# A change to a kernel

A Trainium2 kernel in Tile. Each change is traced through the code before it is run; then its result is given, and at the end why.

## The inputs

From the reference program:

~~~python
D_MODEL = 1024
BATCH = 1
SEQ = 128
DEPTH = 2
DEC_BATCH = 1
DEC_SEQ = 1024
PAST_LEN = 128
GRID_W = 64
EPS = 1e-6
D_CONV = 512
CONV_K = 31
NA_HEADS = 8
HEAD_DIM = 64
D_ATT = NA_HEADS * HEAD_DIM
NA_ROWS = 8
NA_COLS = 16
NA_QCB = 16
NA_KCB = NA_QCB + NA_COLS
ATT_SCALE = HEAD_DIM ** -0.5
Q_BLOCK = 128
D_IN_EVEN = 3 * D_CONV + 4 * D_ATT
SPLITS_EVEN = (D_CONV, 2 * D_CONV, 3 * D_CONV, 3 * D_CONV + D_ATT, 3 * D_CONV + 2 * D_ATT, 3 * D_CONV + 3 * D_ATT)
D_POOL = D_MODEL
POOL_WINDOWS = (2, 4, 8, 16)
POOL_GROUPS = 4
POOL_GD = D_POOL // POOL_GROUPS
kernel_name = 'hybrid_conv_natten_pool_diffusion_step'
_drawn_inputs = setup_inputs
def setup_inputs(seed: int = 0) -> dict:
    key = jax.random.key(seed)
    ks = jax.random.split(key, 32)
    def nrm(k, shape, s):
        return jax.random.normal(k, shape, jnp.float32) * s
    d = D_MODEL
    return {
        'x_prompt': nrm(ks[0], (BATCH, SEQ, d), 1.0),
        'x_sample': nrm(ks[1], (DEC_BATCH, DEC_SEQ, d), 1.0),
        'cache_k_0': nrm(ks[2], (DEC_BATCH, PAST_LEN, NA_HEADS, HEAD_DIM), 1.0),
        'cache_v_0': nrm(ks[3], (DEC_BATCH, PAST_LEN, NA_HEADS, HEAD_DIM), 1.0),
        'c': nrm(ks[4], (DEC_BATCH, d), 1.0),
        'c_ctx': nrm(ks[5], (d,), 1.0),
        'norm_g_0': 1.0 + nrm(ks[6], (d,), 0.02),
        'w_ada_0': nrm(ks[7], (d, 3 * d), 0.5 * d ** -0.5),
        'b_ada_0': nrm(ks[8], (3 * d,), 0.02),
        'w_in_0': nrm(ks[9], (d, D_IN_EVEN), d ** -0.5),
        'conv_w_0': nrm(ks[10], (CONV_K, D_CONV), CONV_K ** -0.5),
        'conv_b_0': nrm(ks[11], (D_CONV,), 0.01),
        'conv_ln_g_0': 1.0 + nrm(ks[12], (D_CONV,), 0.02),
        'conv_ln_b_0': nrm(ks[13], (D_CONV,), 0.01),
        'q_norm_0': 1.0 + nrm(ks[14], (HEAD_DIM,), 0.02),
        'k_norm_0': 1.0 + nrm(ks[15], (HEAD_DIM,), 0.02),
        'rpb_0': nrm(ks[16], (NA_HEADS, 2 * NA_ROWS - 1, 2 * NA_COLS - 1), 0.1),
        'w_out_0': nrm(ks[17], (D_CONV + D_ATT, d), (D_CONV + D_ATT) ** -0.5),
        'norm_g_1': 1.0 + nrm(ks[18], (d,), 0.02),
        'w_ada_1': nrm(ks[19], (d, 3 * d), 0.5 * d ** -0.5),
        'b_ada_1': nrm(ks[20], (3 * d,), 0.02),
        'w_in_1': nrm(ks[21], (d, 2 * D_POOL), d ** -0.5),
        'pool_w_1': nrm(ks[22], (POOL_GROUPS, POOL_GD, POOL_GD), POOL_GD ** -0.5),
        'pool_scale_1': 1.0 + nrm(ks[23], (D_POOL,), 0.02),
        'w_out_1': nrm(ks[24], (D_POOL, d), D_POOL ** -0.5),
    }
def setup_inputs(seed=0):
    import zlib
    import numpy as np
    out = dict(_drawn_inputs(seed))
    spreads = {}
    factors = {'cache_k_0': 7.048,
     'cache_v_0': 5.5,
     'norm_g_0': 2.836,
     'conv_b_0': 8.0,
     'conv_ln_g_0': 8.0,
     'conv_ln_b_0': 38.186,
     'q_norm_0': 8.0,
     'k_norm_0': 3.024,
     'rpb_0': 200.0,
     'norm_g_1': 8.0,
     'b_ada_1': 4.28,
     'pool_scale_1': 68.002}
    for name, (base, spread) in spreads.items():
        noise = np.random.default_rng([zlib.crc32(name.encode()), seed]).standard_normal(out[name].shape)
        drawn = base * np.exp(spread * noise) if base else spread * noise
        out[name] = jnp.asarray(drawn.astype(out[name].dtype))
    for name, factor in factors.items():
        out[name] = (out[name] * factor).astype(out[name].dtype)
    return out
~~~

## The kernel

This version passes the check below. Parts that the changes do not touch are left out, as marked.

~~~python
from collections import deque
from contextlib import ExitStack
import numpy as np
import concourse.bass as bass
import concourse.tile as tile
from concourse import mybir
from concourse.masks import make_identity
F32 = mybir.dt.float32
F32R = mybir.dt.float32r
AF = mybir.ActivationFunctionType
ALU = mybir.AluOpType
AX = mybir.AxisListType
P = 128
EPS = 1e-6
NEG = -1e30
D = 1024
G = 384
SLOT = 1536
WUNIT = 1024
V_C, V_CC, V_NG, V_BA, V_CB, V_LG, V_LB, V_PS, V_QN, V_KN = 0, 8, (16, 48), (24, 56), 80, 84, 88, 92, 100, 101
CB = (0, 8, 24, 32)
JT = (0, 1, 1, 2)
RS = ((0, 0, 0, 0, 0, 1, 2, 3), (4, 5, 6, 7, 8, 8, 8, 8))
DR0 = ((7, 6, 5, 4, 3, 3, 3, 3), (3, 3, 3, 3, 3, 2, 1, 0))
def body(tc, A, O):
    nc = tc.nc
    with ExitStack() as ctx:
        const = ctx.enter_context(tc.tile_pool(name="const", bufs=1))
        wp = ctx.enter_context(tc.tile_pool(name="wp", bufs=2))
        arena = ctx.enter_context(tc.tile_pool(name="arena", bufs=1))
        tmpp = ctx.enter_context(tc.tile_pool(name="tmpp", bufs=5))
        smp = ctx.enter_context(tc.tile_pool(name="smp", bufs=8))
        psp = ctx.enter_context(tc.tile_pool(name="psp", bufs=1, space=bass.MemoryType.PSUM))
        _body(tc, nc, A, O, const, wp, arena, tmpp, smp, psp)
def _body(tc, nc, A, O, const, wp, arena, tmpp, smp, psp):
    ve, se, gp, te, sy = nc.vector, nc.scalar, nc.gpsimd, nc.tensor, nc.sync
    uid = [0]
    def nm(s):
        uid[0] += 1
        return f"{s}_{uid[0]}"
    def slot(i, dtype=F32, name="s"):
        return arena.tile([P, SLOT], dtype, tag=f"S{i}", bufs=1, name=nm(name))
    def bank(tag):
        return psp.tile([P, 512], F32, tag=tag, bufs={"mm": 4, "tp": 2, "cv": 2}[tag], name=nm(tag))
    def tmp(name="t"):
        return tmpp.tile([P, 512], F32, tag="t", name=nm(name))
    def small(n=16, name="sm"):
        t = smp.tile([P, 16], F32, tag="sm", name=nm(name))
        return t[:, :n]
    def gr_tile(dtype=F32):
        return const.tile([P, 2048], dtype, tag="gr", name=nm("gr"))
    gr = gr_tile()
    def gtile(i):
        return gr[:, i * 512 : (i + 1) * 512]
    def f(ap):
        return ap.bitcast(F32)
    ident = const.tile([P, P], F32, name="ident")
    make_identity(nc, ident)
    mhalf = const.tile([P, 16], F32, name="mhalf")
    gp.memset(mhalf, -0.5)
    corr = {}
    for w in (2, 4, 8, 16):
        t = const.tile([P, w], F32, name=f"corr{w}")
        for i in range(w // 2):
            gp.memset(t[:, i : i + 1], float(w) / (w // 2 + i))
        for i in range(w // 2 - 1):
            gp.memset(t[:, w // 2 + i : w // 2 + i + 1], float(w) / (w - 1 - i))
        corr[w] = t
    rows = tmp("rows")
    for r0, src, n in (
        (V_C, A["c"][0], 8), (V_CC, A["c_ctx"], 8), (V_NG[0], A["norm_g_0"], 8), (V_BA[0], A["b_ada_0"], 24),
    ):
        (se if r0 == V_CC else sy).dma_start(rows[r0 : r0 + n, :P], src.rearrange("(r p) -> r p", p=P))
    XS = (12, 13, 14, 15, 17, 19, 20, 12, 13)
    def x_src(t):
        return A["x_prompt"][0] if t == 8 else A["x_sample"][0, t * P : (t + 1) * P, :]
    xt = {}
    def load_x(t):
        xt[t] = slot(XS[t], name="x")[:, :D]
        last["x"] = sy.dma_start(xt[t], x_src(t)).ins
    def rstd_of(ss, n, scale, width=1):
        r = small(width, "rstd")
        gp.tensor_scalar(r, ss, scale, EPS, ALU.mult, ALU.add)
        gp.tensor_tensor(r, r, mhalf[:, :width], ALU.pow)
        return r
    normal = set()
    def norm_x(t):
        if t in normal:
            return
        normal.add(t)
        if t not in xt:
            load_x(t)
        ss = small(1, "ss")
        se.activation(slot(18, name="junk")[:, :D], xt[t], AF.Square, accum_out=ss)
        r = rstd_of(ss, D, 1.0 / D)
        ve.tensor_scalar(xt[t], xt[t], r, None, ALU.mult)
    last = {}
    for t in range(3):
        load_x(t)
    NV, NV0 = 102, 48
    V = const.tile([P, NV], F32, name="V")
    vps = bank("tp")
    te.transpose(out=vps[:, :NV0], in_=rows[:NV0, :P], identity=ident[:NV0, :NV0])
    ve.tensor_copy(V[:, :NV0], vps[:, :NV0])
    th0 = small(16, "thc")
    se.activation(th0, V[:, :16], AF.Tanh, scale=0.5)
    cu = small(16, "cu")
    ve.scalar_tensor_tensor(cu, th0, 1.0, V[:, :16], ALU.add, ALU.mult)
    sc = const.tile([P, 8, 2], F32, name="sc")
    ve.tensor_scalar(sc.rearrange("p k c -> p c k"), cu.rearrange("p (c k) -> p c k", c=2), 0.5, None, ALU.mult)
    vq = const.tile([P, 12], F32, name="vq")
    qn8, lgh, lbh = vq[:, 0:1], vq[:, 1:5], vq[:, 5:9]
    kn = V[:, V_KN : V_KN + 1]
    convw = const.tile([P, 4, 32], F32, name="convw")
    rows2, cwn = tmp("rows2"), tmp("cwn")
    knb = const.tile([P, 64], F32, name="knb")
    late = [
        (rows2[r0 - NV0 : r0 - NV0 + n, :P], src.rearrange("(r p) -> r p", p=P))
        for r0, src, n in (
            (V_CB, A["conv_b_0"], 4), (V_NG[1], A["norm_g_1"], 8), (V_BA[1], A["b_ada_1"], 24),
            (V_LG, A["conv_ln_g_0"], 4), (V_LB, A["conv_ln_b_0"], 4), (V_PS, A["pool_scale_1"], 8),
        )
    ]
    for r0, src in ((V_QN, A["q_norm_0"]), (V_KN, A["k_norm_0"])):
        late.append((
            rows2[r0 - NV0 : r0 - NV0 + 1, :P].rearrange("o (a d) -> o a d", a=2),
            src.unsqueeze(0).unsqueeze(0).broadcast_to([1, 2, 64]),
        ))
    late.append((knb, A["k_norm_0"].unsqueeze(0).broadcast_to([P, 64])))
    late.append((cwn[:31, :], A["conv_w_0"]))
    def late_vectors():
        ps = bank("tp")
        te.transpose(out=ps[:, : NV - NV0], in_=rows2[: NV - NV0, :P], identity=ident[: NV - NV0, : NV - NV0])
        ve.tensor_copy(V[:, NV0:], ps[:, : NV - NV0])
        ve.tensor_scalar(qn8, V[:, V_QN : V_QN + 1], 0.125, None, ALU.mult)
        ve.tensor_scalar(lgh, V[:, V_LG : V_LG + 4], 0.5, None, ALU.mult)
        ve.tensor_scalar(lbh, V[:, V_LB : V_LB + 4], 0.5, None, ALU.mult)
        ps = bank("tp")
        for c in range(4):
            te.transpose(out=ps[:, c * 32 : c * 32 + 31], in_=cwn[:31, c * P : (c + 1) * P], identity=ident[:31, :31])
        ve.tensor_scalar(convw[:, :, :31], ps[:, :P].rearrange("p (c k) -> p c k", c=4)[:, :, :31], 0.5, None, ALU.mult)
    def split(raw, n=WUNIT, c=256):
        hi = wp.tile([P, WUNIT], F32R, tag="whi", bufs=4, name=nm("whi"))
        lo = wp.tile([P, WUNIT], F32R, tag="wlo", bufs=4, name=nm("wlo"))
        se.copy(hi[:, :n], raw[:, :n])
        ve.tensor_tensor(lo[:, :n], raw[:, :n], f(hi[:, :n]), ALU.subtract)
        return hi.rearrange("p (k c) -> p k c", c=c), lo.rearrange("p (k c) -> p k c", c=c)
    def load_raw0(c, u):
        wi = A["w_in_0"]
        mem = slot((18, 20)[c], name="raw")[:, :WUNIT] if u else None
        return load_raw([wi[:, c * P : (c + 1) * P], wi[:, 512 + c * P : 512 + (c + 1) * P]], (4 * u,), mem)[0]
    def load_raw(srcs, at=None, mem=None):
        raws = []
        if srcs and srcs[0].shape[1] == 512:
            for k0 in range(0, srcs[0].shape[0] // P, 2):
                raw = wp.tile([P, WUNIT], F32, tag="raw", bufs=2, name=nm("raw"))
# ... lines 157 to 160 left out
        for k0 in at or range(0, nk, 4):
            n = min(4, nk - k0)
            raw = mem if mem is not None else wp.tile([P, WUNIT], F32, tag="raw", bufs=2, name=nm("raw"))
# ... lines 164 to 172 left out
        return raws
    def wsl(units, part, k, c0, n):
        return units[k // 4][part][:, k % 4, c0 : c0 + n]
    def hsl(hs, part, k, g, a=0, n=G):
        return hs[g][k // 4][part][:, k % 4, a : a + n]
    def chain_ws(out, units, c0, hs, g, nk=8, ks=None):
        for k in ks or range(nk):
            for i, (a, b) in enumerate(((0, 0), (0, 1), (1, 0))):
                te.matmul(out, wsl(units, a, k, c0, P), hsl(hs, b, k, g), start=(k == 0 and i == 0), stop=(k == nk - 1 and i == 2))
    def chain_tok(out, units, hs, t):
        g, a = t // 3, (t % 3) * P
        for k in range(8):
            for i, (p, q) in enumerate(((0, 0), (0, 1), (1, 0))):
                te.matmul(out, hsl(hs, p, k, g, a, P), wsl(units, q, k, 0, 256), start=(k == 0 and i == 0), stop=(k == 7 and i == 2))
    streams, owed = [], [0.0]
    def bg(ns):
        owed[0] += ns
        i = 0
        while owed[0] > 0 and i < len(streams):
            v = next(streams[i], 0)
            if v == 0:
                del streams[i]
            elif v is None:
                i += 1
            else:
                owed[0] -= v
        owed[0] = min(owed[0], 0.0)
    def bg_until(cond):
        while streams and not cond():
            if next(streams[0], 0) == 0:
                del streams[0]
    def dma_later(dst, src):
        with tc.issue_after(last["x"]):
            last["d"] = sy.dma_start(dst, src)
    SH = [const.tile([P, 8, 2], F32, name=f"SH{l}") for l in range(2)]
    SC = [const.tile([P, 8, 2], F32, name=f"SC{l}") for l in range(2)]
    gsc = [tc.dram_tile([2, D], F32, name=f"gsc{l}") for l in range(2)]
    def fin_shift(l, dst, src, k0, n):
        b = V[:, V_BA[l] + k0 : V_BA[l] + k0 + n].unsqueeze(2).broadcast_to([P, n, 2])
        ve.tensor_tensor(dst[:, k0 : k0 + n, :], src, b, ALU.add)
    def fin_scale(l, dst, src, k0, n):
        b = V[:, V_BA[l] + 8 + k0 : V_BA[l] + 8 + k0 + n].unsqueeze(2).broadcast_to([P, n, 2])
        g = V[:, V_NG[l] + k0 : V_NG[l] + k0 + n].unsqueeze(2).broadcast_to([P, n, 2])
        ve.tensor_tensor(dst[:, k0 : k0 + n, :], src, b, ALU.add)
        ve.scalar_tensor_tensor(dst[:, k0 : k0 + n, :], dst[:, k0 : k0 + n, :], 1.0, g, ALU.add, ALU.mult)
    WAS = (0, 1, 4, 5, 2, 3, 6, 7, 8, 9, 10, 11, 16, 21, 22, 23)
    ads = [const.tile([P, P], F32, name=f"ads{i}") for i in range(2)]
    for t in ads:
        gp.memset(t, 0.0)
    for t in range(3):
        norm_x(t)
    first_w, wt = {}, {}
    def load_wada(m):
        for kh in range(2):
            for x in range(2):
                t = slot(WAS[4 * m + 2 * kh + x], name="wada")[:, :D].rearrange("p (k c) -> p k c", c=256)
                c0 = x * D + m * 256
                sy.dma_start(t, A["w_ada_0"][kh * 512 : (kh + 1) * 512, c0 : c0 + 256].rearrange("(k p) c -> p k c", p=P))
                wt[m, kh, x] = t
                if m and late:
                    sy.dma_start(*late.pop(0))
    def load_w0(c, u):
        first_w[c, u] = split(*load_raw0(c, u))
    load_wada(0)
    load_w0(0, 0)
    for t in range(3, 6):
        load_x(t)
    load_w0(1, 0)
    load_wada(1)
    load_wada(2)
    load_w0(0, 1)
    load_w0(1, 1)
    load_wada(3)
    adb = {}
    def ada0_rows(m):
        b = adb[m] = bank("tp")
        for k in range(8):
            for x in range(2):
                for q in range(2):
                    r = 32 * (2 * x + q)
                    te.matmul(
                        b[r : r + 2, :P], sc[:, k, :], wt[m, k // 4, x][:, k % 4, q * P : (q + 1) * P],
                        start=(k == 0), stop=(k == 7), tile_position=(0, r),
                    )
        t = ads[m % 2]
        for r in range(0, P, 32):
            ve.tensor_copy(t[r : r + 2, :], b[r : r + 2, :P])
    def ada0_cols(m):
        adt = adb[m][:, P : 2 * P]
        te.transpose(out=adt[:, :98], in_=ads[m % 2][:98, :], identity=ident[:98, :98])
        av = adt.rearrange("p (x q c) -> p x q c", x=2, q=2)
        fin_shift(0, SH[0], av[:, 0, :, 0:2], 2 * m, 2)
        fin_scale(0, SC[0], av[:, 1, :, 0:2], 2 * m, 2)
    ADS = (14, 15, 17, 16, 12, 13)
    adq = deque()
    def ada_strips(l, col, n, fin):
        st = {}
        def step(k):
            w = slot(ADS[st_i[0] % len(ADS)], name="wad")[:, : 4 * n]
            st_i[0] += 1
            dma_later(w, A[f"w_ada_{l}"][k * P : (k + 1) * P, col : col + 4 * n])
            if k == 0:
                st["b"] = bank("tp")
            for q in range(4):
                r = 32 * q
                te.matmul(
                    st["b"][r : r + 2, :n], sc[:, k, :], w[:, q * n : (q + 1) * n],
                    start=(k == 0), stop=(k == 7), tile_position=(0, r),
                )
            if k == 7:
                fin(st["b"])
        for k in range(8):
            adq.append(lambda k=k: step(k))
    st_i = [0]
    def ada_steps(n=None):
        while adq and n != 0:
            adq.popleft()()
            n = None if n is None else n - 1
    def ada_cols(l, b, c0):
        t = tmp("adr")
# ... lines 293 to 309 left out
    def ada_gate(l, b, n, q0, a0):
        r, hb = tmp("gr"), tmp("gb")
        g0 = 0
        for q in range(q0, 4):
            a = a0 if q == q0 else 0
            p = slice(32 * q, 32 * q + 2)
            src = A[f"b_ada_{l}"][2 * D + g0 : 2 * D + g0 + n - a]
            sy.dma_start(hb[p, a:n], src.unsqueeze(0).broadcast_to([2, n - a]))
            ve.tensor_tensor(r[p, a:n], b[p, a:n], hb[p, a:n], ALU.add)
            ve.tensor_scalar(r[p, a:n], r[p, a:n], 0.5, None, ALU.mult)
            sy.dma_start(gsc[l][:, g0 : g0 + n - a], r[p, a:n])
            g0 += n - a
    def ada_rest():
        def fin11(b):
            ada_cols(1, b, 12)
            ada_gate(1, b, G, 1, P)
        ada_strips(0, 2 * D, 256, lambda b: ada_gate(0, b, 256, 0, 0))
        ada_strips(1, 0, G, lambda b: ada_cols(1, b, 0))
        ada_strips(1, 4 * G, G, fin11)
    def load_gates(l):
        gt = {}
        for c in range(2):
            for hf in range(2):
                gt[c, hf] = gtile(2 * c + hf)
                sy.dma_start(gt[c, hf], gsc[l][c : c + 1, hf * 512 : (hf + 1) * 512].broadcast_to([P, 512]))
        return gt
    def make_h(g, src, l, hs):
        for k in range(8):
            h_chunk(g, src, l, hs, k, "tp" if k % 2 == 0 else "cv")
    def h_chunk(g, src, l, hs, k, tag):
        b = bank(tag)
        for i in range(3):
            te.transpose(out=b[:, i * P : (i + 1) * P], in_=src[i][:, k * P : (k + 1) * P], identity=ident)
        hi, lo = hsl(hs, 0, k, g), hsl(hs, 1, k, g)
        t = tmp("h")
        for a, e, c in ((0, G, 0),) if g < 2 else ((0, 256, 0), (256, G, 1)):
            s, o = SC[l][:, k, c : c + 1], SH[l][:, k, c : c + 1]
            se.activation(t[:, a:e], b[:, a:e], AF.Identity, bias=o, scale=s)
        ve.tensor_copy(hi, t[:, :G])
        (ve if k % 2 else gp).tensor_tensor(lo, t[:, :G], f(hi), ALU.subtract)
    def hslots(ids):
        return [
            tuple(slot(i, F32R, "h").rearrange("p (k t) -> p k t", t=G) for i in ids[2 * kh : 2 * kh + 2]) for kh in range(2)
        ]
    h0 = {}
    def make_h0(g):
        h0[g] = hslots(range(4 * g, 4 * g + 4))
        for t in range(3 * g, 3 * g + 3):
            norm_x(t)
        make_h(g, [xt[t] for t in range(3 * g, 3 * g + 3)], 0, h0)
    def first_chains():
        bs = {(0, 0): (bank("mm"), bank("mm")), (1, 0): (bank("mm"), bank("mm")), (0, 1): (bank("cv"), bank("cv"))}
        def C(k, which=((0, 0), (1, 0), (0, 1))):
            for x, g in which:
                w = [first_w[x, 0], first_w[x, 1]]
                for i in range(2):
                    chain_ws(bs[x, g][i][:, :G], w, i * P, h0, g, ks=(k,))
        def T(k, g):
            h_chunk(g, [xt[t] for t in range(3 * g, 3 * g + 3)], 0, h0, k, "tp")
        h0[0] = hslots(range(4))
        ada0_rows(0)
        ada0_cols(0)
        T(0, 0)
        T(1, 0)
        for k in range(2):
            C(k, ((0, 0),))
        for t in range(3, 6):
            norm_x(t)
        h0[1] = hslots(range(4, 8))
        for k in range(2):
            C(k, ((1, 0),))
        T(0, 1)
        T(1, 1)
        ada0_rows(1)
        for k in range(2):
            C(k, ((0, 1),))
        ada0_cols(1)
        for k in (2, 3):
            for g in range(2):
                T(k, g)
        for m in (2, 3):
            ada0_rows(m)
            C(2 * m - 2)
            ada0_cols(m)
            T(2 * m, 0)
            T(2 * m, 1)
            C(2 * m - 1, ((0, 0), (1, 0)))
            T(2 * m + 1, 0)
            T(2 * m + 1, 1)
            C(2 * m - 1, ((0, 1),))
        for x in bs:
            for k in (6, 7):
                C(k, (x,))
        return bs
    vs = tc.dram_tile([D, 512], F32, name="vscr")
    y0d = tc.dram_tile([9 * P, D], F32, name="y0scr")
    VP = const.tile([P, 512], F32, name="VP")
    US = (21, 22, 23)
    UW = 1198
    PIECES = {0: ((0, G, 0),), 1: ((G, G, 0),), 2: ((2 * G, 256, 0), (1024 + 15, P, 256))}
    zc, za, qkn = {}, {}, {}
    ut = {}
    def silu2(ps, out, n=G):
        th = tmp("th")
        se.activation(th[:, :n], ps, AF.Tanh, scale=0.5)
        ve.scalar_tensor_tensor(out, th[:, :n], 1.0, ps, ALU.add, ALU.mult)
    NPTS = (6, 14, 15, 15)
    ready, done, accs = {}, [], {}
    def pool_tap(c, g, k):
        u = ut[c]
        if g not in zc:
            zc[g] = slot(18 + g, name="zc").rearrange("p (k t) -> p k t", t=G)
        z = zc[g][:, c, :]
        w = convw[:, c, k : k + 1]
        pr = z if k == 0 else gr[:, 1200 + (k % 2) * 400 : 1200 + (k % 2) * 400 + G]
        for off, n, o in PIECES[g]:
            src = u[:, off + k : off + k + n]
            if k == 0:
                se.activation(pr[:, o : o + n], src, AF.Identity, bias=V[:, V_CB + c : V_CB + c + 1], scale=w)
            else:
                se.activation(pr[:, o : o + n], src, AF.Copy, scale=w)
        if k:
            gp.tensor_tensor(z, z, pr, ALU.add)
    def tap(c, g, k):
        u = ut[c]
        if k == NPTS[c]:
            accs[c, g] = bank("cv")
        z = zc[g][:, c, :]
        for off, n, o in PIECES[g]:
            src = u[:, off + k : off + k + n]
            acc = accs[c, g][:, o : o + n]
            zp = z[:, o : o + n]
            ve.scalar_tensor_tensor(
                zp if k == 30 else acc, src, convw[:, c, k : k + 1], zp if k == NPTS[c] else acc, ALU.mult, ALU.add
            )
    def conv_stream():
        seq = [(c, g) for c in range(4) for g in range(3)]
        ahead = 0
        for i, (c, g) in enumerate(seq):
            while ready.get(c, 0) < min(3, g + 2):
                yield None
            for k in range(ahead, NPTS[c]):
                pool_tap(c, g, k)
            ahead = 0
            for k in range(NPTS[c], 31):
                tap(c, g, k)
                if i + 1 < len(seq) and ahead < NPTS[seq[i + 1][0]] and ready.get(seq[i + 1][0], 0) >= min(3, seq[i + 1][1] + 2):
                    pool_tap(*seq[i + 1], ahead)
                    ahead += 1
                yield 480.0 if g < 2 else 530.0
            if g == 2:
                done.append(c)
    normed = []
    def ln_stream():
        for g in range(3):
            for v in layer_norm(g):
                yield v
            normed.append(g)
    def layer_norm(g):
        st, bs = {}, []
        def stats_in(i):
            b = bank("tp")
            for c in range(4):
                te.transpose(out=b[:, c * P : (c + 1) * P], in_=zc[g][:, c, i * P : (i + 1) * P], identity=ident)
            bs.append(b)
        def stats(i):
            b = bs.pop(0)
            s6, mv = small(6, "bn"), small(2, "mv")
            ve.bn_stats(s6, b)
            ve.bn_aggr(mv, s6)
            r = rstd_of(mv[:, 1:2], 1, 1.0)
            mr = small(1, "mr")
            ve.tensor_scalar(mr, mv[:, 0:1], r, -1.0, ALU.mult, ALU.mult)
            y = gtile(i)
            se.activation(y, b, AF.Identity, bias=mr, scale=r)
            st[i] = y
        def act_in(c):
            b = bank("tp")
            for i in range(3):
                te.transpose(out=b[:, i * P : (i + 1) * P], in_=st[i][:, c * P : (c + 1) * P], identity=ident)
            bs.append(b)
        def act(c):
            b = bs.pop(0)
            x2 = tmp("x2")
            se.activation(x2[:, :G], b[:, :G], AF.Identity, bias=lbh[:, c : c + 1], scale=lgh[:, c : c + 1])
            th = tmp("th")
            se.activation(th[:, :G], x2[:, :G], AF.Tanh)
            ve.scalar_tensor_tensor(zc[g][:, c, :], th[:, :G], 1.0, x2[:, :G], ALU.add, ALU.mult)
        stats_in(0)
        yield 300.0
        for i in range(3):
            stats(i)
            if i < 2:
                stats_in(i + 1)
            yield 1200.0
        act_in(0)
        yield 300.0
        for c in range(4):
            act(c)
            if c < 3:
                act_in(c + 1)
            yield 900.0
    def p_ab(c):
        def glu(c, g, pa_, pb_):
            if g == 0:
                ut[c] = slot(US[c], name="u")[:, :UW] if c < 3 else gr[:, :UW]
                gp.memset(ut[c][:, 0:15], 0.0)
                gp.memset(ut[c][:, 1039:1054], 0.0)
                gp.memset(ut[c][:, 1182:1197], 0.0)
            th = tmp("th")
            se.activation(th[:, :G], pb_[:, :G], AF.Tanh, scale=0.5)
            for a, n, d in ((0, G, 15 + g * G),) if g < 2 else ((0, 256, 15 + 768), (256, P, 1054)):
                ve.scalar_tensor_tensor(ut[c][:, d : d + n], th[:, a : a + n], 1.0, pa_[:, a : a + n], ALU.add, ALU.mult)
            ready[c] = g + 1
        def chains(x, g, W):
            pa_, pb_ = bank("mm"), bank("mm")
            chain_ws(pa_[:, :G], W, 0, h0, g)
            chain_ws(pb_[:, :G], W, P, h0, g)
            glu(x, g, pa_, pb_)
        def fn(W):
            if c == 0:
                with tc.manual_schedule(engines={mybir.EngineType.PE}):
                    bs = first_chains()
                late_vectors()
                for x, g in bs:
                    glu(x, g, *bs[x, g])
                make_h0(2)
                chains(1, 1, units[1])
            for g in range(2 if c < 2 else 0, 3):
                chains(c, g, W)
                bg(6000)
                ada_steps(2 if c else 1)
        return fn
    def p_v(vb):
        def fn(W):
            for t in range(0, 9, 2):
                b = bank("mm")
                n = min(2, 9 - t)
                for i in range(n):
                    chain_tok(b[:, i * 256 : (i + 1) * 256], W, h0, t + i)
                if t == 8:
                    se.copy(VP[:, vb * 256 : (vb + 1) * 256], b[:, :256])
                else:
                    s = tmp("vst")
                    se.copy(s, b)
                    se.dma_start(
                        vs[t * P : (t + 2) * P, vb * 256 : (vb + 1) * 256].rearrange("(a p) c -> p a c", p=P),
                        s.rearrange("p (a c) -> p a c", a=2),
                    )
                bg(4500)
                ada_steps(1)
            if vb == 1:
                se.dma_start(O[3][0], VP.rearrange("p (h d) -> p h d", d=64))
        return fn
    def qk_at(t, pr):
        return qkn[t // 3, pr // 2][:, t % 3, (pr % 2) * 256 : (pr % 2) * 256 + 256]
    def p_qk(pr):
        def fn(W):
            if pr == 0:
                ada_steps()
            if pr == 2:
                bg_until(lambda: len(done) >= 1)
            for t in range(0, 9, 2):
                n = min(2, 9 - t)
                b = bank("mm")
                for i in range(n):
                    chain_tok(b[:, i * 256 : (i + 1) * 256], W, h0, t + i)
                sq = tmp("sq")
                se.activation(sq[:, : n * 256], b[:, : n * 256], AF.Square)
                ss = small(4 * n, "ssq")
                ve.tensor_reduce(ss, sq[:, : n * 256].rearrange("p (h d) -> p h d", d=64), AX.X, ALU.add)
                r = rstd_of(ss, 64, 1.0 / 64, 4 * n)
                for i in range(n):
                    tt = t + i
                    if (tt // 3, pr // 2) not in qkn:
                        qkn[tt // 3, pr // 2] = slot(12 + (tt // 3) * 2 + pr // 2, name="qk").rearrange("p (t c) -> p t c", c=512)
                    ve.tensor_tensor(
                        qk_at(tt, pr).rearrange("p (h d) -> p h d", d=64),
                        b[:, i * 256 : (i + 1) * 256].rearrange("p (h d) -> p h d", d=64),
                        r[:, 4 * i : 4 * i + 4].unsqueeze(2).broadcast_to([P, 4, 64]),
                        ALU.mult,
                    )
                if t == 8:
                    s = tmp("kst")
                    gp.tensor_tensor(
                        s[:, :P].rearrange("p (h d) -> p h d", d=64),
                        qk_at(8, pr)[:, P:].rearrange("p (h d) -> p h d", d=64),
                        knb.unsqueeze(1).broadcast_to([P, 2, 64]),
                        ALU.mult,
                    )
                    gp.dma_start(O[2][0, :, 2 * pr : 2 * pr + 2, :], s[:, :P].rearrange("p (h d) -> p h d", d=64))
                bg(3200)
        return fn
    def p_gb(blk):
        def fn(W):
            if blk == 0:
                bg_until(lambda: len(done) >= 3)
                streams.append(ln_stream())
            for s in range(2):
                for g in range(3):
                    if g not in za:
                        za[g] = slot(21 + g, name="za").rearrange("p (k t) -> p k t", t=G)
                    b = bank("mm")
                    chain_ws(b[:, :G], W, s * P, h0, g)
                    silu2(b[:, :G], za[g][:, 2 * blk + s, :])
                    bg(1500)
# ... lines 616 to 630 left out
    TB = tc.dram_tile([16, 3, 8, 15, 32], F32, name="tbias")
    def bias_table():
        t = slot(16, name="neg")
        gp.memset(t[:, :1440], NEG)
        dma_later(TB.rearrange("a b c d e -> (a b) (c d e)"), t[:, :1440])
        rp = A["rpb_0"]
        cs = 3 * 8 * 15 * 32
        def fill(jt, cq, n, w0, dw, i0, di):
            dst = bass.AP(TB.tensor, TB.offset + cq * cs + jt * 3840 + w0, [[32, 120], [cs + dw, n], [1, 16]])
            src = bass.AP(rp.tensor, rp.offset + i0, [[31, 120], [di, n], [1, 16]])
            sy.dma_start(dst, src)
# ... lines 642 to 646 left out
    EX = tc.dram_tile([8, 16, 3, 8, 256], F32, name="texp")
    def bias_windows():
        for m in range(8):
            sy.dma_start(
                EX[m].rearrange("q j h k -> (q j h) k"),
                TB[:, :, :, 7 - m : 15 - m, :].rearrange("q j h r w -> (q j h) (r w)"),
            )
    hold = {}
    BS = ((0, 1), (6, 7))
    QS = ((2, 3), (10, 11))
    KS = ((4, 5), (9, 12))
    VS = ((None, 8), (14, 16))
    bias = {}
    def bias_init(hf):
        for e in range(2):
            bias[hf, e] = slot(BS[hf][e], name="bias").rearrange("p (j k) -> p j k", k=512)
            win = bias[hf, e][:, :, 128:512] if hf == 0 else bias[hf, e][:, :, 0:384]
            cx = bias[hf, e][:, :, 0:128] if hf == 0 else bias[hf, e][:, :, 384:512]
            (gp if hf else ve).memset(win, NEG)
            (gp if hf else ve).memset(cx, 0.0)
    def bias_load(pr, hf):
        runs = ((0, 5), (5, 6), (6, 7), (7, 8)) if hf == 0 else ((0, 1), (1, 2), (2, 3), (3, 4), (4, 8))
        for e in range(2):
            h = 2 * pr + e
            for a, b in runs:
                off = 128 + RS[0][a] * 32 if hf == 0 else (RS[1][a] - 4) * 32
                m = 7 - DR0[hf][a]
                sy.dma_start(
                    bias[hf, e][a * 16 : b * 16, :, off : off + 256],
                    EX[m : m + b - a, :, :, h, :].rearrange("m q j k -> (m q) j k"),
                )
    vwd = tc.dram_tile([4, 5, P, 512], F32, name="vwin")
    def ctx_v():
        flat = A["cache_v_0"][0].rearrange("m h d -> m (h d)")
        s = flat.rearrange("(r w) c -> r w c", r=4)
        for j in range(4):
            rot = CB[j] % 32
            if rot == 0:
                dma_later(vwd[j, 4], flat)
            else:
                d = vwd[j, 4].rearrange("(r w) c -> r w c", r=4)
                dma_later(d[:, : 32 - rot, :], s[:, rot:, :])
                dma_later(d[:, 32 - rot :, :], s[:, :rot, :])
    def v_windows():
        for j in range(4):
            sy.dma_start(
                vwd[j, 0:4].rearrange("x (r w) c -> (x r) (w c)", r=4),
                vs.rearrange("(g w) c -> g w c", w=64)[:, CB[j] : CB[j] + 32, :].rearrange("g w c -> g (w c)"),
            )
    def v_load(pr):
        vw = {}
        for jj in range(2):
            x = VS[pr % 2][jj]
            t = (slot(x, name="vw") if x is not None else gr_tile())[:, :1280].rearrange("p (x c) -> p x c", c=P)
            sy.dma_start(t, vwd[2 * jj : 2 * jj + 2, :, :, pr * P : (pr + 1) * P].rearrange("j x m c -> m (j x) c"))
            for j in range(2):
                vw[2 * jj + j] = [t[:, 5 * j + x, :] for x in range(5)]
        return vw
    qkT = {}
    H = (slice(0, 64), slice(64, 128))
    def prep(pr):
        st = {}
        def two_parts(b, hi, lo, sc_):
            se.activation(hi, b, AF.Copy, scale=sc_)
            return lambda: ve.scalar_tensor_tensor(lo, b, sc_, f(hi), ALU.mult, ALU.subtract)
        def q_half(i, tag):
            if i == 0:
                st["q"] = [slot(x, F32R, "q")[:, :D] for x in QS[pr % 2]]
            b = bank(tag)
            for t in range(4):
                o = b.rearrange("p (j r c) -> p r j c", j=4, c=16)[:, 2 * t : 2 * t + 2, :, :]
                te.transpose(out=o, in_=qk_at(4 * i + t, pr)[:, 0:P], identity=ident)
            o = slice(i * 512, (i + 1) * 512)
            return two_parts(b, st["q"][0][:, o], st["q"][1][:, o], qn8)
        def k_half(i, tag):
            b = bank(tag)
            for t in range(4):
                te.transpose(out=b[:, t * P : (t + 1) * P], in_=qk_at(4 * i + t, pr)[:, P : 2 * P], identity=ident)
            if i == 0:
                st["k"] = [slot(x, F32R, "k") for x in KS[pr % 2]]
            o = slice(256 + i * 512, 768 + i * 512)
            return two_parts(b, st["k"][0][:, o], st["k"][1][:, o], kn)
        def rest(tag):
# ... lines 730 to 741 left out
            def later():
                ve.tensor_tensor(lv, cx, f(hv), ALU.subtract)
                ve.tensor_scalar(qc[:, 0:P], b[:, 0:P], qn8, None, ALU.mult)
                ve.tensor_scalar(qc[:, P : 2 * P], b[:, P : 2 * P], kn, None, ALU.mult)
                for x in (kh, kl):
                    gp.tensor_scalar(x[:, 1280:1536], f(x[:, 0:256]), 1.0, 0.0, ALU.mult, ALU.add)
            return later
        return [lambda x: q_half(0, x), lambda x: q_half(1, x), lambda x: k_half(0, x), lambda x: k_half(1, x), rest]
    def za_tok(c, a, n):
        out = []
        while n > 0:
            g = a // G
            m = min(n, (g + 1) * G - a)
            out.append((za[g][:, c, a - g * G : a - g * G + m], m))
            a, n = a + m, n - m
        return out
    def scores(step):
# ... lines 759 to 762 left out
        def matmuls(i):
# ... lines 764 to 770 left out
            ps.append(wp.tile([P, 2, 512], F32, tag="whi", bufs=4, name=nm("p")))
            sts.append(small(8, "st"))
            for e in range(2):
                ve.tensor_tensor_reduce(
                    out=ps[i][:, e, :], in0=bs[e], in1=bias[hf, e][:, JT[j], :], scale=-1.0, scalar=3e38, op0=ALU.add, op1=ALU.min,
                    accum_out=sts[i][:, e : e + 1],
                )
        def exp(i, e):
            p, st = ps[i][:, e, :], sts[i]
            se.activation(p, p, AF.Exp, bias=st[:, e : e + 1], scale=-1.0, accum_out=st[:, 2 + e : 3 + e])
        def norm(i):
            st = sts[i]
            ve.reciprocal(st[:, 4:6], st[:, 2:4])
            for e in range(2):
                gp.tensor_scalar(ps[i][:, e, :], ps[i][:, e, :], st[:, 4 + e : 5 + e], 0.0, ALU.mult, ALU.add)
        return matmuls, exp, norm, ps
    def turn(tb, p):
        for x in range(4):
            te.transpose(out=tb[:, x * P : (x + 1) * P], in_=p[:, x * P : (x + 1) * P], identity=ident)
# ... lines 790 to 800 left out
        def gate():
            r = 0
            for zp, m in za_tok(pr, hf * 512, 512):
                nr = m // 64
                zv = zp.rearrange("p (r c) -> p r c", c=64)[:, :, 16 * j0 : 16 * j0 + 32].rearrange("p r (j c) -> p r j c", j=2)
                ov = ob[:, : 2 * P].rearrange("p (j r c) -> p r j c", j=2, c=16)[:, r : r + nr, :, :]
                ve.tensor_tensor(zv, ov, zv, ALU.mult)
                r += nr
        return gate
    def prompt_attention(pr):
# ... lines 811 to 813 left out
        def first(tag):
# ... lines 815 to 817 left out
            for e in range(2):
                ve.tensor_reduce(st[:, e : e + 1], bs[e][:, :P], AX.X, ALU.max)
            ve.tensor_scalar(st[:, 2:4], st[:, 0:2], -1.0, None, ALU.mult)
            for e in range(2):
                se.activation(pp[:, e * P : (e + 1) * P], bs[e][:, :P], AF.Exp, bias=st[:, 2 + e : 3 + e], accum_out=st[:, 4 + e : 5 + e])
            def later():
                ve.reciprocal(st[:, 6:8], st[:, 4:6])
                for e in range(2):
                    gp.tensor_scalar(pp[:, e * P : (e + 1) * P], pp[:, e * P : (e + 1) * P], st[:, 6 + e : 7 + e], 0.0, ALU.mult, ALU.add)
            return later
        def second(tag):
            tb = bank(tag)
            for e in range(2):
                te.transpose(out=tb[:, e * P : (e + 1) * P], in_=pp[:, e * P : (e + 1) * P], identity=ident)
            return lambda: ve.tensor_copy(pp[:, 2 * P : 4 * P], tb[:, : 2 * P])
        def third(tag):
            ob = bank(tag)
            for e in range(2):
                te.matmul(
                    ob[64 * e : 64 * e + 64, :P], VP[:, pr * P + 64 * e : pr * P + 64 * e + 64], pp[:, (2 + e) * P : (3 + e) * P],
                    start=True, stop=True,
                )
            zv = za[2][:, pr, 256:384]
            return lambda: ve.tensor_tensor(zv, ob[:, :P], zv, ALU.mult)
        return first, second, third
    STEPS = [(pr, hf, j0) for pr in range(4) for hf in range(2) for j0 in (0, 2)]
    def attention_ahead(g):
        if g == 0:
            bias_init(0)
            bias_load(0, 0)
        elif g == 1:
            for piece in prep(0):
                piece("cv")()
            bias_init(1)
            bias_load(0, 1)
            with tc.issue_after(last["ck"]):
                hold["V"] = v_load(0)
    def first_scores():
        mm, ex, norm, ps = hold["S"] = scores(STEPS[0])
        for i in range(2):
            mm(i)
            for e in range(2):
                ex(i, e)
            norm(i)
    def new_pt():
        return [wp.tile([P, 2, 512], F32, tag="wlo", bufs=4, name=nm("pt")) for _ in range(2)]
    def attention():
        E = mybir.EngineType
        with tc.manual_schedule(engines={E.PE, E.Activation, E.DVE}):
            attention_steps()
    def attention_steps():
        nonlocal gr
        n = len(STEPS)
        sc_, vw, pts = {0: hold["S"]}, {0: hold["V"]}, {}
        right = load_right(0, (13, 15, 17, 2, 3, 4))
        for s in range(n + 1):
            i, pr = s % 4, s // 4
            last_ = pr == 3
            nxt = None
            if s + 1 < n:
                nxt = sc_[s + 1] = scores(STEPS[s + 1])
# ... lines 879 to 882 left out
            if i == 0 and pr < 4:
                pieces = prep(pr + 1) if pr < 3 else []
                prompt = prompt_attention(pr)
                ab = ([*prompt, None], [None] * 4) if last_ else ((pieces[0], pieces[2], pieces[4], prompt[1]), (pieces[1], pieces[3], prompt[0], prompt[2]))
            if s == n - 2:
                zs_part(0, 0)
# ... lines 889 to 892 left out
            if s == n:
                out0_ahead(1)
                units[L0_AT] = [split(*r) for r in raws[L0_AT]]
            if nxt:
                nxt[1](0, 0)
            a = ab[0][i]("cv") if s < n and ab[0][i] else None
            gate = values(STEPS[s - 1], pts.pop(s - 1), vw[STEPS[s - 1][0]]) if s else None
            if nxt:
                nxt[1](0, 1)
# ... lines 902 to 919 left out
            if nxt:
                nxt[1](1, 1)
            b = ab[1][i]("tp") if ab[1][i] else None
            tb = bank("tp")
            turn(tb, ps[1][:, 1, :])
# ... lines 925 to 934 left out
            if s == n - 3:
                gr = gr_tile()
                hold["gate"] = load_gates(0)
                y_of(0)
# ... lines 939 to 941 left out
    def load_right(l, ids, ahead=2):
        hi = [slot(i, F32R, "wrh").rearrange("p (k c) -> p k c", c=512) for i in ids[:3]]
        lo = [slot(i, F32R, "wrl").rearrange("p (k c) -> p k c", c=512) for i in ids[3:]]
        rvs = []
        def load(k0):
            raw = wp.tile([P, WUNIT], F32, tag="raw", bufs=2, name=nm("raw"))
            rvs.append(raw.rearrange("p (k c) -> p k c", c=512))
            sy.dma_start(rvs[-1], A[f"w_out_{l}"][k0 * P : (k0 + 2) * P, 512:1024].rearrange("(k p) c -> p k c", p=P))
# ... lines 950 to 963 left out
    def zsplit(zt, t, ids):
        g, a = t // 3, (t % 3) * P
        hi, lo = (slot(i, F32R, "zs")[:, :D].rearrange("p (k t) -> p k t", t=P) for i in ids)
        for kh in range(2):
            zpart((hi, lo), zt[g, kh][:, :, a : a + P], kh)
        return hi, lo
    def zpart(zs, src, kh):
        hi, lo = (z[:, 4 * kh : 4 * kh + 4, :] for z in zs)
        se.copy(hi, src)
        ve.tensor_tensor(lo, src, f(hi), ALU.subtract)
    def out_left(zs, WL, c0=0, n=512):
        b = bank("mm")
        for k in range(8):
            for i, (p, q) in enumerate(((0, 0), (0, 1), (1, 0))):
                te.matmul(b[:, c0 : c0 + n], zs[p][:, k, :], WL[k // 2][q][:, k % 2, c0 : c0 + n], start=(k == 0 and i == 0), stop=(k == 7 and i == 2))
        return b
    def out_right(zs, WR):
        b = bank("mm")
        for k in range(8):
            for i, (p, q) in enumerate(((0, 0), (0, 1), (1, 0))):
                te.matmul(b, zs[p][:, k, :], WR[q][k // 3][:, k % 3, :], start=(k == 0 and i == 0), stop=(k == 7 and i == 2))
        return b
    def add_gated(y, b, hf, gate):
        t = tmp("og")
        ve.tensor_tensor(t, b, gate, ALU.mult)
        yv = y[:, hf * 512 : (hf + 1) * 512]
        gp.tensor_tensor(yv, yv, t, ALU.add)
# ... lines 991 to 993 left out
    def y_of(t):
        y0[t] = slot((0, 1, 6, 16)[t % 4], name="y")[:, :D]
        sy.dma_start(y0[t], x_src(t))
    def zs_part(t, kh):
        g, a = t // 3, (t % 3) * P
        if t not in zs0:
            zs0[t] = [slot(i, F32R, "zs")[:, :D].rearrange("p (k t) -> p k t", t=P) for i in ((5, 8), (7, 9))[t % 2]]
        zpart(zs0[t], (zc, za)[kh][g][:, :, a : a + P], kh)
    def out0_ahead(t):
        first_out[t] = out_right(zs0[t], hold["R"])
    def out0(WL, WR, gate):
        xn = []
        for t in range(9):
# ... lines 1007 to 1011 left out
            zs, y = zs0[t], y0[t]
            b = first_out.get(t) or out_right(zs, WR)
            add_gated(y, b, 1, gate[c, 1])
            add_gated(y, out_left(zs, WL), 0, gate[c, 0])
            gp.dma_start(y0d[t * P : (t + 1) * P, :], y)
            s2 = small(2, "ss2")
            for hf in range(2):
                j = tmp("junk")
                se.activation(j, y[:, hf * 512 : (hf + 1) * 512], AF.Square, accum_out=s2[:, hf : hf + 1])
            ss = small(1, "ss")
            ve.tensor_tensor(ss, s2[:, 0:1], s2[:, 1:2], ALU.add)
            r = rstd_of(ss, D, 1.0 / D)
            ve.tensor_scalar(y, y, r, None, ALU.mult)
            xn.append(y)
            if t % 3 == 2:
# ... lines 1027 to 1030 left out
    def out1(WL, WR, gate, z1):
        pend = None
        for t in range(9):
            y = slot((17, 16, 0, 1)[t % 4], name="y")[:, :D]
            sy.dma_start(y, y0d[t * P : (t + 1) * P, :])
            zs = zsplit(z1, t, ((19, 22), (13, 15))[t % 2])
# ... lines 1037 to 1050 left out
    UPS = (0, 1)
    DS = ((2, 3), (6, 7))
    z1, dd = {}, {}
    PU0, PU1, PUW = 8, 8 + 1024 + 8, 8 + 1024 + 8 + 128 + 8
    SEG = ((0, PU0, G, 0, 1, 0), (1, PU0 + G, G, 0, 0, 0), (2, PU0 + 2 * G, 256, 0, 0, 1), (2, PU1, P, 256, 1, 1))
    def p_u(gi_):
        def fn(W):
            w = 2 << gi_
            for s in range(2):
                u = slot(UPS[s], name="up")[:, :PUW]
                gp.memset(u[:, 0:PU0], 0.0)
                gp.memset(u[:, PU0 + 1024 : PU1], 0.0)
                gp.memset(u[:, PU1 + P : PUW], 0.0)
                for g in range(3):
                    b = bank("mm")
                    chain_ws(b[:, :G], W, s * P, h1, g)
                    if g < 2:
                        se.copy(u[:, PU0 + g * G : PU0 + (g + 1) * G], b[:, :G])
                    else:
                        se.copy(u[:, PU0 + 768 : PU0 + 1024], b[:, :256])
                        se.copy(u[:, PU1 : PU1 + P], b[:, 256:G])
                    bg(2500)
                hi, lo = (slot(i, F32R, "d")[:, : 3 * G] for i in DS[s])
                dd[s] = (hi, lo)
                streams.append(pool_stream(u, hi, lo, w))
        return fn
    def pool_stream(u, hi, lo, w):
        for seg in SEG:
            pool_seg(u, seg, hi, lo, w)
            yield 1000.0 + 500 * w.bit_length()
# ... lines 1081 to 1106 left out
    def p_g(gi_):
        def fn(W):
            for s in range(2):
                k = 2 * gi_ + s
                for g in range(3):
                    if (g, k // 4) not in z1:
                        z1[g, k // 4] = slot(Z1S[g][k // 4], name="z1").rearrange("p (k t) -> p k t", t=G)
                    b = bank("mm")
                    chain_ws(b[:, :G], W, s * P, h1, g)
                    silu2(b[:, :G], z1[g, k // 4][:, k % 4, :])
                    bg(3500)
        return fn
    def p_pool(gi_):
        def fn(W):
            bg_until(lambda: False)
            for s in range(2):
                k = 2 * gi_ + s
                for g in range(3):
                    b = bank("mm")
                    n = 0
                    for kk in range(2):
                        for p, q in ((0, 0), (0, 1), (1, 0)):
                            te.matmul(
                                b[:, :G], wsl(W, p, kk, s * P, P), dd[kk][q][:, g * G : (g + 1) * G], start=(n == 0), stop=(n == 5)
                            )
                            n += 1
                    zv = z1[g, k // 4][:, k % 4, :]
                    ve.scalar_tensor_tensor(zv, b[:, :G], V[:, V_PS + k : V_PS + k + 1], zv, ALU.mult, ALU.mult)
        return fn
    wi0, wi1 = A["w_in_0"], A["w_in_1"]
    items = []
    for c in range(4):
        items.append(([wi0[:, c * P : (c + 1) * P], wi0[:, 512 + c * P : 512 + (c + 1) * P]], p_ab(c)))
    for vb in range(2):
        items.append(([wi0[:, 2560 + vb * 256 : 2560 + (vb + 1) * 256]], p_v(vb)))
    for pr in range(4):
        items.append(([wi0[:, 1536 + pr * P : 1536 + (pr + 1) * P], wi0[:, 2048 + pr * P : 2048 + (pr + 1) * P]], p_qk(pr)))
    for blk in range(2):
        items.append(([wi0[:, 3072 + blk * 256 : 3072 + (blk + 1) * 256]], p_gb(blk)))
    def keep(key, then=None):
        def fn(W):
            hold[key] = W
            if then:
                then()
        return fn
    items.append(([wi0[:, 1024:1280]], keep("GA")))
    items.append(([wi0[:, 1280:1536]], lambda W: p_ga(hold["GA"], W)))
    L0_AT = len(items) + 1
    items.append(([], lambda W: attention()))
    items.append(([A["w_out_0"][0:512, 0:512]], keep("L0")))
    def go_out0():
        out0(hold["L0"] + hold["L1"], hold["R"], hold["gate"])
    items.append(([A["w_out_0"][512:1024, 0:512]], keep("L1", go_out0)))
    for gi_ in range(4):
        items.append(([wi1[:, gi_ * 256 : (gi_ + 1) * 256]], p_u(gi_)))
        items.append(([wi1[:, 1024 + gi_ * 256 : 1024 + (gi_ + 1) * 256]], p_g(gi_)))
        items.append(([A["pool_w_1"][gi_]], p_pool(gi_)))
    items.append(([A["w_out_1"][0:512, 0:512]], keep("L0")))
    def go_out1():
        *_, WR = load_right(1, (10, 11, 12, 14, 18, 21))
        gate = load_gates(1)
        out1(hold["L0"] + hold["L1"], WR, gate, z1)
    items.append(([A["w_out_1"][512:1024, 0:512]], keep("L1", go_out1)))
    ada_rest()
    streams.append(conv_stream())
    raws = {0: (), 1: ()}
    units = {c: [first_w[c, 0], first_w[c, 1]] for c in range(2)}
    def ensure(i_split, i_raw):
        for j in range(len(items)):
            if j <= i_raw and j not in raws:
                raws[j] = load_raw(items[j][0])
            if j <= i_split and j not in units:
                units[j] = [split(*r) for r in raws[j]]
    ahead = {0: (1, 1), L0_AT - 3: (1, 1), L0_AT - 2: (0, 0), L0_AT - 1: (0, 0), L0_AT: (1, 1), L0_AT + 1: (0, 1), len(items) - 3: (1, 1), len(items) - 2: (1, 1)}
    for i in range(len(items)):
        a, b = ahead.get(i, (1, 2))
        ensure(i + a, i + b)
        if i == 1:
            bias_table()
        if i == 7:
            bias_windows()
        if i == 8:
            ctx_v()
            v_windows()
        items[i][1](units[i])
_INS = ['x_prompt', 'x_sample', 'cache_k_0', 'cache_v_0', 'c', 'c_ctx', 'norm_g_0', 'w_ada_0', 'b_ada_0',
        'w_in_0', 'conv_w_0', 'conv_b_0', 'conv_ln_g_0', 'conv_ln_b_0', 'q_norm_0', 'k_norm_0', 'rpb_0',
        'w_out_0', 'norm_g_1', 'w_ada_1', 'b_ada_1', 'w_in_1', 'pool_w_1', 'pool_scale_1', 'w_out_1']
_OUTS = [(1, 128, 1024), (1, 1024, 1024), (1, 128, 8, 64), (1, 128, 8, 64)]
def kernel(**inputs):
    import numpy as _np
    import concourse.bacc as _bacc
    from concourse.bass_utils import run_bass_kernel_spmd as _run
    nc = _bacc.Bacc("TRN2", target_bir_lowering=False, num_devices=1)
    arrays, a_in, a_out = {}, {}, []
    for name in _INS:
        a = _np.ascontiguousarray(inputs[name])
        arrays[f"in_{name}"] = a
        a_in[name] = nc.dram_tensor(f"in_{name}", a.shape, mybir.dt.from_np(a.dtype), kind="ExternalInput").ap()
    for i, shape in enumerate(_OUTS):
        a_out.append(nc.dram_tensor(f"out_{i}", shape, mybir.dt.float32, kind="ExternalOutput").ap())
    with tile.TileContext(nc, schedule_with_timeline_sim=True) as tc:
        body(tc, a_in, a_out)
    r = _run(nc, [arrays], core_ids=[0])
    return tuple(r.results[0][f"out_{i}"] for i in range(len(_OUTS)))
~~~

## The check

Each version is built for the chip and then run in the instruction-level simulator with its race detector on. The run must end, and the outputs must be finite and agree with the reference within bounds. A version can fail by a data race, a semaphore race, a deadlock, NaN or inf, wrong values, a read of memory that it has not written, or a refusal by the build. The simulator fills memory that was never written with NaN and refuses most reads of bytes that still belong to an earlier tile. Tile gives a tile its slot at its first write; tiles of one tag take their slots in the order in which the code first writes them, while other ready work may be reordered; a deadlock over slots is found when the kernel is built. The race detector takes semaphore waits and drains, with what follows from them, as order. Queue order serves between TensorE's matmuls and transposes, except in the row-tile case below; on another engine it does not order a compute instruction's write after an earlier compute instruction's read, whatever the distance. It also counts as data races, when nothing orders them, two engines on one PSUM bank and 32-partition quadrant, reads included; two matmuls from different row tiles of one tiling mode into one bank and quadrant; and two Pool instructions in which different Q7 cores both read or both write the same 16 partitions, the cores being counted from each operand's start partition. A wait on an engine's compute instruction covers its earlier compute instructions. Most reads of SBUF or PSUM bytes last written under another tensor's name are refused, padding included.

## Change 1, to the kernel above

~~~diff
--- before.py
+++ after.py
@@ -91,7 +91,7 @@
         if t not in xt:
             load_x(t)
         ss = small(1, "ss")
-        se.activation(slot(18, name="junk")[:, :D], xt[t], AF.Square, accum_out=ss)
+        se.activation(gr[:, :D], xt[t], AF.Square, accum_out=ss)
         r = rstd_of(ss, D, 1.0 / D)
         ve.tensor_scalar(xt[t], xt[t], r, None, ALU.mult)
     last = {}
@@ -231,18 +231,20 @@
                 wt[m, kh, x] = t
                 if m and late:
                     sy.dma_start(*late.pop(0))
-    def load_w0(c, u):
-        first_w[c, u] = split(*load_raw0(c, u))
+    raw0 = {}
+    def split_w0(c, u):
+        first_w[c, u] = split(*raw0[c, u])
     load_wada(0)
-    load_w0(0, 0)
+    raw0[0, 0] = load_raw0(0, 0)
     for t in range(3, 6):
         load_x(t)
-    load_w0(1, 0)
+    raw0[1, 0] = load_raw0(1, 0)
     load_wada(1)
     load_wada(2)
-    load_w0(0, 1)
-    load_w0(1, 1)
+    raw0[0, 1] = load_raw0(0, 1)
+    raw0[1, 1] = load_raw0(1, 1)
     load_wada(3)
+    split_w0(0, 0)
     adb = {}
     def ada0_rows(m):
         b = adb[m] = bank("tp")
@@ -361,7 +363,7 @@
         bs = {(0, 0): (bank("mm"), bank("mm")), (1, 0): (bank("mm"), bank("mm")), (0, 1): (bank("cv"), bank("cv"))}
         def C(k, which=((0, 0), (1, 0), (0, 1))):
             for x, g in which:
-                w = [first_w[x, 0], first_w[x, 1]]
+                w = [first_w[x, 0], first_w.get((x, 1))]
                 for i in range(2):
                     chain_ws(bs[x, g][i][:, :G], w, i * P, h0, g, ks=(k,))
         def T(k, g):
@@ -375,6 +377,7 @@
             C(k, ((0, 0),))
         for t in range(3, 6):
             norm_x(t)
+        split_w0(1, 0)
         h0[1] = hslots(range(4, 8))
         for k in range(2):
             C(k, ((1, 0),))
@@ -393,9 +396,13 @@
             ada0_cols(m)
             T(2 * m, 0)
             T(2 * m, 1)
+            if m == 2:
+                split_w0(0, 1)
             C(2 * m - 1, ((0, 0), (1, 0)))
             T(2 * m + 1, 0)
             T(2 * m + 1, 1)
+            if m == 2:
+                split_w0(1, 1)
             C(2 * m - 1, ((0, 1),))
         for x in bs:
             for k in (6, 7):
@@ -528,8 +535,11 @@
             glu(x, g, pa_, pb_)
         def fn(W):
             if c == 0:
-                with tc.manual_schedule(engines={mybir.EngineType.PE}):
+                E = mybir.EngineType
+                with tc.manual_schedule(engines={E.PE, E.Activation, E.DVE}):
                     bs = first_chains()
+                units.update({x: [first_w[x, 0], first_w[x, 1]] for x in range(2)})
+                W = units[0]
                 late_vectors()
                 for x, g in bs:
                     glu(x, g, *bs[x, g])
@@ -1170,7 +1180,7 @@
     ada_rest()
     streams.append(conv_stream())
     raws = {0: (), 1: ()}
-    units = {c: [first_w[c, 0], first_w[c, 1]] for c in range(2)}
+    units = {0: None, 1: None}
     def ensure(i_split, i_raw):
         for j in range(len(items)):
             if j <= i_raw and j not in raws:
~~~

### Trace

1. The diff, in order.
   - `norm_x`: the discarded squares go to `gr[:, :D]` (const tag "gr", 2048 columns) and no longer to a new tile of tag S18.
   - `load_w0` is cut in two: `raw0[c, u] = load_raw0(c, u)` stays where the load was, and `split_w0` does the split later. Tags raw, S18, S20, whi and wlo.
   - Only `split_w0(0, 0)` runs before `first_chains`.
   - `C` takes `first_w.get((x, 1))`.
   - `split_w0(1, 0)` follows the norms of tiles 3 to 5; `(0, 1)` and `(1, 1)` are in the m = 2 trip.
   - The manual schedule covers PE, Activation and DVE; `units` is filled after the chains and `W` is rebound.
   - `units` starts as `{0: None, 1: None}`.

2. Is every weight half split before a matmul names it? `wsl` uses `units[k // 4]`, so k = 0..3 touches element 0 and k = 4..7 element 1. `C` builds `w` afresh on each call.
   - First trips: `C(k, ((0, 0),))`, k = 0, 1 needs `first_w[0, 0]`, which exists. `C(k, ((1, 0),))` comes after `split_w0(1, 0)`. `C(k, ((0, 1),))` has x = 0.
   - Middle, m = 2: `C(2)` and `C(3)` use element 0 only; element 1 is never indexed.
   - m = 3: `C(4)` and `C(5)` use element 1 of both x. Both splits ran in the m = 2 trip.
   - Last: k = 6, 7 likewise. No None is indexed.

3. Does None leak through `units`? At i = 0, `ahead[0]` is (1, 1), and `ensure` finds keys 0 and 1 in `raws` and `units`, so nothing is split from `()`. `fn(None)` runs with c == 0, and `W = units[0]` follows `units.update` before `chains(c, g, W)`. `chains(1, 1, units[1])` also follows the update. At i = 1 the loop evaluates `units[1]` anew and gets the pair. Both names are closures of `_body`, bound before the call. This closes.

4. Raw buffers. Tag raw has two slots, and u = 0 uses them for (0, 0) and (1, 0). The u = 1 loads go to `slot((18, 20)[c])`. The next raw tile is asked for at i = 1 in `ensure`, after all four splits in code order. So no load has to take a raw slot whose reader comes later in the code. (The middle of `load_raw` is left out; the printed call passes `at` and `mem` as before.)

5. Could S18 or S20 be overwritten before the late split reads it? The old junk used S18 in the norms of tiles 3 to 5, which now come before `split_w0(0, 1)`. With the old destination, a junk tile would have been written between load and split. The new `norm_x` writes `gr`, so S18 holds the raw tile first and `zc[0]` next. `zc` begins in `pool_tap`, run from `bg(6000)` after `first_chains`. S20 is `XS[6]`: `load_x(6)` is reached in `make_h0(2)`, again after `split_w0(1, 1)`. `zc[2]` is later still. This closes on the order of the lines.

6. Does `gr` hold live data when junk lands in columns 0 to 1023? Its other users are `pool_tap` products at 1200..1583 and 1600..1983, `ut[3]` at 0..1197, and `gtile` in the layer norm. The last junk write is tile 8, in `make_h0(2)` of `p_ab(0)`, before that function's first `bg(6000)`. `ut[3]` begins at c = 3 with `gp.memset(ut[c][:, 0:15], 0.0)`, a later write to the same tile by another engine, which Tile tracks and orders. Nobody reads the junk. `gr` is rebound only in `attention_steps`, when `norm_x` is finished. The shape is [128, 1024] in a 2048 wide tile, F32 in SBUF, legal for ScalarE. Repeated Activation writes to one tile are write-after-write pairs that Tile records by access history.

7. Can the wider manual schedule deadlock? The three engines now each follow code order inside the block, so it is enough that each wait is met by something earlier in the code.
   - tmp: five slots. `rows2` and `cwn` hold two until `late_vectors`, after the block; `rows` is freed by its transpose into `vps`. Three remain for the "h" tiles, and each is freed by its two DVE or Pool readers in the same chunk.
   - tp: two banks. `ada0_rows(m)` holds one until `ada0_cols(m)`; between the two only `C` runs, on mm and cv banks. So `h_chunk` always gets one.
   - mm: four and cv: two are all held by `bs` to the end of the block. `h_chunk` takes only "tp" here, so no one asks for a third cv.
   - whi and wlo: four slots, four splits.
   - small: eight; `ss` and `rstd` of three norms are freed by their own scaling.

8. Do the DMA loads feeding the ordered engines wait on those engines later in code? `raw0` loads have fresh or free slots, since no S18 junk tile now precedes `raw0[0, 1]`. wada slots 0 to 11, 16 and 21 to 23 are first uses. Tiles 3 to 5 go to slots 15, 17 and 19, also first uses. `rows2` and `cwn` are written by the pops in `load_wada(1..3)`: 12 chances for 10 entries. No load depends on a later ACT or DVE instruction.

9. h slots against wada. `h0[0]` kh = 0 takes slots 0, 1 (wada 0, kh 0) after `ada0_rows(0)`. `h0[1]` kh = 0 takes 4, 5, from the same m. k ≥ 4 writes slots 2, 3, 6, 7 (wada 1), first at `T(4, 0)`, after `ada0_rows(1)`. Each reader precedes its overwriter on the PE order, and Tile's release waits cover the engine change.

10. PSUM. The PE order of transposes and matmuls is unchanged in text, and each chain keeps its own bank, with its start at k == 0. `ada0_rows` puts four groups into different quadrants of one bank, and per the Trainium skill's PSUM page groups in different quadrants are independent. The diff alters none of this. The splits use `se.copy` into F32R and a DVE subtract with SBUF operands, as before, so the numbers are the same.

11. Weighing. No step found a fault that must occur. The riskiest new access is the late read of S18 and S20 by `split_w0(0, 1)` and `(1, 1)`. It closes on `se.activation(gr[:, :D], xt[t], ...)` clearing S18 of junk, and on `load_x(6)` and `zc` coming after the splits. What remains is the manual order of three engines, whose slot counts hold in step 7. The forecast is a pass.

Verdict before the run: it passes the check (chance of passing: 84 in 100).

### Result

The version passed the check. It also gave the right result on a Trainium2 chip.

## Why change 1 passed

A near version deadlocked:

~~~text
DeadlockException: Deadlock detected!
Tile neg_168_1030 (needed by I-1031, InstMemset from kernel.py::644) is waiting for a slot of tag 'S16' of pool 'arena' (bufs=1); all of that tag's slots are held by wada_39_220.
Tile u_112_738 (needed by I-739, InstMemset from kernel.py::523) is waiting for a slot of tag 'S21' of pool 'arena' (bufs=1); all of that tag's slots are held by wada_40_223.
Tile u_114_745 (needed by I-746, InstMemset from kernel.py::523) is waiting for a slot of tag 'S22' of pool 'arena' (bufs=1); all of that tag's slots are held by wada_41_226.
[cut]
~~~

From that version to this one:

~~~diff
--- before.py
+++ after.py
@@ -92,5 +92,5 @@
             load_x(t)
         ss = small(1, "ss")
-        se.activation(slot(18, name="junk")[:, :D], xt[t], AF.Square, accum_out=ss)
+        se.activation(gr[:, :D], xt[t], AF.Square, accum_out=ss)
         r = rstd_of(ss, D, 1.0 / D)
         ve.tensor_scalar(xt[t], xt[t], r, None, ALU.mult)
~~~

The fragile place is tag S18, which has one slot. `raw0[0, 1]` now fills it before `first_chains`, and only `split_w0(0, 1)`, in the m = 2 trip, frees it. In between, `norm_x` runs for tiles 3 to 5.

With `slot(18, name="junk")`, each of those Squares needs S18. The split's `se.copy`, without which S18 is not freed, comes later on Activation, and `tc.manual_schedule(engines={E.PE, E.Activation, E.DVE})` keeps that engine in code order. The Square would wait for a copy that stands behind it. `se.activation(gr[:, :D], xt[t], ...)` asks for no S18 tile, so the circle does not form.

The near version differs only in this line. Its printed message shows what likely follows: tile 3 is not normalised, and neither `split_w0(1, 0)` nor the chains after it run. `ada0_rows(3)` is then never reached, so `wada_39_220`, `wada_40_223` and `wada_41_226` keep S16, S21 and S22. No entry for S18 is in the part printed.

In the earlier kernel `load_w0` split straight after the load, before those norms in the code, and Activation was not in the manual schedule.

The deciding rule is one slot per tag, first written in code order, on an engine held to code order. It comes from the code and the stated check.

The trace in hindsight. Step 5 decided it: it saw the junk tile of the norms of tiles 3 to 5 falling between the load and the split of S18, and named the `gr` line as the cure.

Step 5 is false in "a junk tile would have been written between load and split". Tile withholds S18 until the raw tile is released, so the Square could not have been issued, and the near version deadlocked in the build.

The recounted numbers agree: 12 chances for 10 late entries, S15, S17 and S19 for tiles 3 to 5, and `gr` ranges 1200..1583 and 1600..1983. The pass settles the doubt left in step 11 about slot counts under the manual order. Step 4 leaned on left-out lines of `load_raw` and said so.

To carry over. When a split or copy is moved later and its engine is put under a manual schedule, check every tile of the source's single-slot tag that is first written between load and split: if its writer precedes the split on that engine, the build deadlocks.
